# A change to a kernel

A Trainium2 kernel in Tile. Each change is traced through the code before it is run; then its result is given, and at the end why.

## The inputs

From the reference program:

~~~python
D_MODEL = 2048
BATCH = 1
SEQ = 256
DEPTH = 1
SB_HEADS = 16
SB_HEAD_DIM = 128
SB_BLOCK = 128
GDN_HEADS = 16
GDN_K_DIM = 128
GDN_V_DIM = 128
GDN_CONV = 4
GDN_CHUNK = 64
D_FF = -(-8 * D_MODEL // (3 * 256)) * 256
EPS = 1e-6
D_SB = SB_HEADS * SB_HEAD_DIM
D_GDN_K = GDN_HEADS * GDN_K_DIM
D_GDN_V = GDN_HEADS * GDN_V_DIM
D_GDN_QKV = 2 * D_GDN_K + D_GDN_V
IN_SPLITS = (D_SB, D_SB, D_SB, D_GDN_QKV, D_GDN_V, GDN_HEADS, GDN_HEADS, D_MODEL, D_MODEL)
IN_OFFSETS = tuple(int(o) for o in np.cumsum(IN_SPLITS)[:-1])
D_IN = int(sum(IN_SPLITS))
kernel_name = 'hybrid_stickbreak_gdn_adaln_block'
_drawn_inputs = setup_inputs
def setup_inputs(seed: int = 0) -> dict:
    key = jax.random.key(seed)
    ks = jax.random.split(key, 20)
    f32 = jnp.float32
    nrm = lambda k, shape, s: jax.random.normal(k, shape, f32) * s
    gain = lambda k, shape: 1.0 + 0.02 * jax.random.normal(k, shape, f32)
    dt = jnp.exp(jax.random.uniform(ks[10], (DEPTH, GDN_HEADS), f32, np.log(1e-3), np.log(1e-1)))
    return {
        'x': nrm(ks[0], (BATCH, SEQ, D_MODEL), 1.0),
        'c': nrm(ks[1], (BATCH, D_MODEL), 1.0),
        'w_mod': nrm(ks[2], (DEPTH, D_MODEL, 6 * D_MODEL), 0.5 * D_MODEL ** -0.5),
        'b_mod': nrm(ks[3], (DEPTH, 6 * D_MODEL), 0.02),
        'norm1_w': gain(ks[4], (DEPTH, D_MODEL)),
        'w_in': nrm(ks[5], (DEPTH, D_MODEL, D_IN), D_MODEL ** -0.5),
        'q_norm_w': gain(ks[6], (DEPTH, SB_HEAD_DIM)),
        'k_norm_w': gain(ks[7], (DEPTH, SB_HEAD_DIM)),
        'conv_w': nrm(ks[8], (DEPTH, GDN_CONV, D_GDN_QKV), GDN_CONV ** -0.5),
        'a_log': jnp.log(jax.random.uniform(ks[9], (DEPTH, GDN_HEADS), f32, 1.0, 16.0)),
        'dt_bias': dt + jnp.log(-jnp.expm1(-dt)),
        'o_norm_w': gain(ks[11], (DEPTH, GDN_V_DIM)),
        'p_a': nrm(ks[12], (DEPTH, D_SB, D_MODEL), D_SB ** -0.5),
        'p_b': nrm(ks[13], (DEPTH, D_GDN_V, D_MODEL), D_GDN_V ** -0.5),
        'w_out': nrm(ks[14], (DEPTH, D_MODEL, D_MODEL), D_MODEL ** -0.5),
        'norm2_w': gain(ks[15], (DEPTH, D_MODEL)),
        'w_gate': nrm(ks[16], (DEPTH, D_MODEL, D_FF), D_MODEL ** -0.5),
        'w_up': nrm(ks[17], (DEPTH, D_MODEL, D_FF), D_MODEL ** -0.5),
        'w_down': nrm(ks[18], (DEPTH, D_FF, D_MODEL), D_FF ** -0.5),
    }
def setup_inputs(seed=0):
    import zlib
    import numpy as np
    out = dict(_drawn_inputs(seed))
    spreads = {}
    factors = {'b_mod': 2.701,
     'norm1_w': 8.0,
     'q_norm_w': 22.054,
     'k_norm_w': 21.933,
     'a_log': 2.87,
     'o_norm_w': 8.0,
     'norm2_w': 8.0}
    for name, (base, spread) in spreads.items():
        noise = np.random.default_rng([zlib.crc32(name.encode()), seed]).standard_normal(out[name].shape)
        drawn = base * np.exp(spread * noise) if base else spread * noise
        out[name] = __import__('jax').numpy.asarray(drawn.astype(out[name].dtype))
    for name, factor in factors.items():
        out[name] = (out[name] * factor).astype(out[name].dtype)
    return out
~~~

## The kernel

This version passes the check below. Parts that the changes do not touch are left out, as marked.

~~~python
from collections import deque
from contextlib import ExitStack
import numpy as np
import concourse.bass as bass
import concourse.tile as tile
from concourse import mybir
F32 = mybir.dt.float32
F32R = mybir.dt.float32r
AF = mybir.ActivationFunctionType
ALU = mybir.AluOpType
AX = mybir.AxisListType
PSUM = bass.MemoryType.PSUM
P = 128
D = 2048
T = 256
NB = T // P
KT = D // P
H = 16
HG = 4
NG = H // HG
# ... lines 21 to 39 stand in the diff
OFF_GQ, OFF_GK, OFF_GV = 6144, 8192, 10240
OFF_Z, OFF_BA, OFF_GA, OFF_GB = 12288, 14336, 14368, 16416
def shape_constants():
    r = np.arange(P)[:, None]
    c = np.arange(P)[None, :]
    q = np.arange(64)[None, :]
# ... lines 46 to 57 left out
class Job:
    def __init__(self, w, c0, act, done, kt=KT, chan=False, pump=2, hooks=None, before=None, tag="acc", kb=0):
        self.w, self.c0, self.act, self.done = w, c0, act, done
        self.kt, self.chan, self.pump = kt, chan, pump
        self.hooks = hooks or {}
        self.before = before
        self.tag, self.kb = tag, kb
def body(tc, cst, x, c, w_mod, b_mod, norm1_w, w_in, q_norm_w, k_norm_w, conv_w, a_log, dt_bias,
# ... lines 66 to 71 left out
    cp = ctx.enter_context(tc.tile_pool(name="cp", bufs=1))
    wp = ctx.enter_context(tc.tile_pool(name="wp", bufs=1))
    big = ctx.enter_context(tc.tile_pool(name="big", bufs=6))
    ps = ctx.enter_context(tc.tile_pool(name="ps", bufs=4, space=PSUM))
    def bank(name, tag="ms"):
        return ps.tile([P, 512], F32, tag=tag, name=name)
    def s16(name, dt=F32):
        return big.tile([P, 16, T], dt, tag="s16", name=name)
    def mm(o, lhsT, rhs, start=True, stop=True):
        nc.tensor.matmul(o, lhsT=lhsT, rhs=rhs, start=start, stop=stop, skip_group_check=True)
    def tt(o, a, b, op):
        nc.vector.tensor_tensor(out=o, in0=a, in1=b, op=op)
    def stt(o, a, s, b, op0, op1, **kw):
        nc.vector.scalar_tensor_tensor(out=o, in0=a, scalar=s, in1=b, op0=op0, op1=op1, **kw)
    def act(o, i, f, **kw):
        nc.scalar.activation(out=o, in_=i, func=f, **kw)
    def f32(t):
        return t.bitcast(F32)
    cs = cp.tile([P, 8 * P + 64 * len(LEVELS)], F32, name="cs")
    nc.sync.dma_start(out=cs, in_=cst)
    ident, ones, triU, triL, negtriL, negones, maskS, m1 = (cs[:, i * P:(i + 1) * P] for i in range(8))
# ... lines 93 to 95 left out
        nc.scalar.copy(out=rmask[:, i], in_=m)
    triUr, negtriLr, negonesr, onesr = (rmask[:, i] for i in range(4))
    xm = [m.bitcast(mybir.dt.uint32) for m in xmask]
    def tr(o, i):
        nc.tensor.transpose(o, i, ident)
# ... lines 101 to 116 left out
    qkw = cp.tile([P, 2], F32, name="qkw")
# ... lines 118 to 121 left out
    def rsqrt(o, i):
        nc.gpsimd.tensor_tensor(out=o, in0=i, in1=half[:, 0:o.shape[-1]], op=ALU.pow)
    def mod_steps(i, acc, tag, width, bufs):
# ... lines 125 to 128 left out
        tiles = {}
# ... lines 130 to 135 left out
        for n, (k, j) in enumerate(parts):
# ... lines 137 to 140 left out
            yield
    def mod_cols(acc, o):
        for j in range(2):
            b = bank("pb_mod")
            for i in range(8):
                k = 8 * j + i
                mm(b[:, i * 64:(i + 1) * 64], acc[:, k * P:(k + 1) * P], ones[:, 0:64])
            nc.vector.tensor_copy(out=o[:, 8 * j:8 * j + 8], in_=b[:, 0:512:64])
            yield
    def mod_bcast(acc, o, pool):
        for j in range(4):
            sl = slice(j * 512, (j + 1) * 512)
            hi = pool.tile([P, 512], F32R, tag="c2", name="bch", bufs=4)
            lo = pool.tile([P, 512], F32R, tag="c2", name="bcl", bufs=4)
            nc.scalar.copy(out=hi, in_=acc[:, sl])
            tt(lo, acc[:, sl], f32(hi), ALU.subtract)
            yield
            b = bank("pb_bc")
            mm(b, onesr, hi, True, False)
            mm(b, onesr, lo, False, True)
# ... lines 161 to 166 stand in the diff
        credit[0] = min(credit[0] + n, 3.0) if n < 100 else n
        n = int(credit[0])
        credit[0] -= n
        while n > 0 and chains:
            try:
                next(chains[0])
                n -= 1
# ... lines 174 to 179 stand in the diff
    def pump_bg(n=1):
        while n > 0 and background and "tp" in tph:
            try:
                next(background[0])
                n -= 1
            except StopIteration:
                background.popleft()
    guard = []
    def order():
        if ORD:
            g = tc.manual_schedule(engines={getattr(mybir.EngineType, e) for e in ORD})
            g.__enter__()
            guard.append(g)
    def unorder():
        while guard:
            guard.pop().__exit__(None, None, None)
    def run_jobs(jobs, bg_every=0, outer=(), bg_from=0):
        steps = [(j, q) for group in outer for q in range(group[0].kt // 2) for j in group]
        n_outer = len(steps)
        steps += [(j, q) for j in jobs for q in range(j.kt // 2)]
        ns = len(steps)
        raws, splits = {}, {}
        def load(n):
            j, q = steps[n]
# ... lines 204 to 252 stand in the diff
                        mm(acc[b], ah[:, ka, s], wl[:, kk], False, last)
                if n < n_outer and sums:
# ... lines 255 to 261 stand in the diff
            if q == j.kt // 2 - 1:
                j.done(acc)
    tps_cm = tc.tile_pool(name="tps", bufs=1, reuse_waits="tile")
    tps = tps_cm.__enter__()
    acc01 = big.tile([P, 2, D], F32, tag="s16", name="acc01")
    accb = big.tile([P, 2, D], F32, tag="s16", name="accb")
    nc.gpsimd.memset(acc01, 0.0)
    nc.sync.dma_start(out=acc01[0:1, 0], in_=b_mod[D:2 * D].rearrange("(o d) -> o d", o=1))
    nc.sync.dma_start(out=acc01[0:1, 1], in_=b_mod[0:D].rearrange("(o d) -> o d", o=1))
    mcols = cp.tile([P, 4, KT], F32, name="mcols")
    pieces = ((0, 4), (4, 4), (8, 4), (12, 2), (14, 2))
    def u_sums(pi):
        k0, kn = pieces[pi]
        c0, cn = k0 * P, kn * P
        kg = 4 // kn
        for g in range(KT // kg):
            t = tps.tile([P, 2, kg, cn], F32, tag="smod", name="smod", bufs=9)
            for n, v0 in enumerate((D, 0)):
# ... lines 280 to 300 left out
    for _ in range(8):
# ... lines 302 to 316 left out
    cwv = cw.rearrange("p a b -> p (a b)")
# ... lines 318 to 326 left out
    for j in range(KT // 2):
        pt = bank("pb_u")
# ... lines 329 to 332 left out
        nc.scalar.copy(out=xT[:, 2 * j:2 * j + 2], in_=pt.rearrange("p (a t) -> p a t", t=T))
    wbah = tps.tile([P, KT, 32], F32R, name="wbah")
    wbal = tps.tile([P, KT, 32], F32R, name="wbal")
    nc.scalar.copy(out=wbah, in_=wba)
# ... lines 337 to 340 left out
    def u_piece(pi):
        k0, kn = pieces[pi]
        for _ in sums.pop():
# ... lines 344 to 346 left out
        for k in range(k0, k0 + kn, 2):
            for i in range(2):
                act(xT[:, k + i], xT[:, k + i], AF.Identity, scale=mcols[:, 0, k + i:k + i + 1],
                    bias=mcols[:, 1, k + i:k + i + 1])
# ... lines 351 to 360 left out
    beta = cp.tile([P, NB, H], F32, name="beta")
    gt = cp.tile([P, NB, H], F32, name="gt")
    gth = cp.tile([P, NB, H], F32R, name="gth")
    gtl = cp.tile([P, NB, H], F32R, name="gtl")
    egc = cp.tile([P, NB, H], F32, name="egc")
    edec = cp.tile([P, H], F32, name="edec")
    def gdn_scalars():
        baT = cp.tile([32, T], F32, name="baT")
        nc.vector.tensor_copy(out=baT, in_=pba[0][0:32, 0:T])
        pt = bank("pb_ba2")
# ... lines 371 to 379 left out
        nc.vector.reciprocal(out=beta, in_=gs[:, 0])
        y = gs[:, 1]
        tt(y, ba[:, :, 16:32], adt[:, 1:2, :].to_broadcast([P, NB, H]), ALU.add)
        act(gs[:, 2], y, AF.Abs)
        act(gs[:, 2], gs[:, 2], AF.Exp, scale=-1.0)
        act(gs[:, 2], gs[:, 2], AF.Ln, bias=1.0)
        stt(gs[:, 3], y, 0.0, gs[:, 2], ALU.max, ALU.add)
        act(ea, adt[:, 0], AF.Exp)
        stt(gt, gs[:, 3], -1.0, ea.unsqueeze(1).to_broadcast([P, NB, H]), ALU.mult, ALU.mult)
        nc.scalar.copy(out=gth, in_=gt)
        tt(gtl, gt, f32(gth), ALU.subtract)
        pg = bank("pb_g")
        mm(pg[:, 0:32], triU, gt.rearrange("p a b -> p (a b)"))
        mm(pg[:, 32:48], triL, gt[:, 0])
        act(egc, pg[:, 0:32].rearrange("p (a b) -> p a b", b=H), AF.Exp)
        act(edec, pg[:, 32:48], AF.Exp)
    def bc(v, n=P):
        return v.unsqueeze(2).to_broadcast([P, v.shape[1], n])
    def mid(v, n):
# ... lines 399 to 423 stand in the diff
        sysv = lambda t: t.rearrange("p (s n) -> p s n", n=P)
        bv, L, Dm, attT = (sysv(wA[:, i]) for i in range(4))
        U, Tm = (sysv(wB[:, i]) for i in range(2))
        tp = tph["tp"]
        obp = tph["obp"]
        X = wB[:, 2, 0:512].rearrange("p (s n) -> p s n", n=64)
        u0 = four(wB[:, 2, 512:1024])
        u0e = four(wB[:, 3, 0:512])
        k0 = four(wB[:, 3, 512:1024])
        rr = tp.tile([P, 2, 16], F32, tag="rr", name="rr", bufs=2)
        r = rr[:, 1]
        rq, rk = r[:, 0:8], r[:, 8:16]
        co = tp.tile([P, 3, 8], F32, tag="co", name="co", bufs=2)
        brk, nbrk2, bge = co[:, 0], co[:, 1], co[:, 2, 0:4]
        sso = tp.tile([P, 4, 8], F32, tag="sso", name="sso", bufs=2)
        flat = lambda t: t.rearrange("p s n -> p (s n)")
        h2 = lambda n, dt=F32: four(tp.tile([P, 512], dt, tag="h2", name=n, bufs=H2))
        level = [0, 0]
# ... lines 442 to 625 stand in the diff
        tph["tp"] = tph["cm"].__enter__()
        tph["obp"] = big.tile([P, NB, D], F32, tag="s16", name="obp")
        gdn_scalars()
    part = []
    def park(i):
        def done(acc):
            if not part:
                part.append(big.tile([P, 4, 2, 512], F32, tag="s16", name="part"))
            for n in range(2):
                nc.scalar.copy(out=part[0][:, i, n], in_=acc[n])
        return done
    jobs = []
    outer = ([], [])
    for g in range(NG):
        tl = {}
        def begin(tl=tl):
            if "tp" not in tph:
                return
            while len(chains) > 1:
# ... lines 645 to 647 left out
        for i, n in enumerate("qkv"):
            def done(acc, tl=tl, n=n, i=i, g=g, begin=begin):
                if g == 0 and n == "q":
                    open_phase()
                    begin()
                conv_done(tl[n], i * 4 + g, part[0][:, i] if g == 1 else None)(acc)
                if n == "v":
                    chains.append(gdn_chain(g, tl["q"], tl["k"], tl["v"]))
            c0 = (OFF_GQ, OFF_GK, OFF_GV)[i] + g * 512
            tag = "ms" if n == "v" else "acc"
            piece_hook = lambda lo, hi: {k0: (lambda pi=pi: u_piece(pi)) for pi, (k0, _) in enumerate(pieces)
                                         if n == "q" and lo <= k0 < hi}
            bf = begin if i == 0 else None
            if g == 0:
                outer[1].append(Job(w_in, c0, uact, done, chan=True, pump=0, before=bf, tag=tag, hooks=piece_hook(8, 16)))
            elif g == 1:
                outer[0].append(Job(w_in, c0, uact, park(i), kt=8, chan=True, pump=0, tag=tag, hooks=piece_hook(0, 8)))
                jobs.append(Job(w_in, c0, uact, done, kt=8, kb=8, chan=True, pump=PUMP_G2, before=bf))
            else:
                jobs.append(Job(w_in, c0, uact, done, chan=True, pump=PUMP_G2 if g == 2 else PUMP_GL, before=bf))
    oa = {}
    def sb_chain(g, qs, ks, vs):
        if g == 0:
            oa["h"], oa["l"] = s16("oah", F32R), s16("oal", F32R)
            tc.keep_in_program_order(nc.scalar.preload_act_table_set("natural_log_exp_and_others"))
        tp = tph["tp"]
        w = big.tile([P, 4, 1024], F32, tag="s16", name="sbw")
        qT, kT = (w[:, i].rearrange("p (h t) -> p h t", h=HG) for i in range(2))
# ... lines 676 to 759 stand in the diff
            while len(chains) > 1:
                pump(1)
            for i, n in enumerate("qkv"):
                tl[n] = tph["tp"].tile([P, NB, 512], F32, tag=f"t4{i}", name=f"s{n}", bufs=2)
        for i, n in enumerate("qkv"):
            def done(acc, tl=tl, n=n, g=g):
                for b in range(NB):
                    nc.scalar.copy(out=tl[n][:, b], in_=acc[b])
                if n == "v":
                    chains.append(sb_chain(g, tl["q"], tl["k"], tl["v"]))
            jobs.append(Job(w_in, (OFF_SBQ, OFF_SBK, OFF_SBV)[i] + g * 512, uact, done, pump=PUMP_S if g else PUMP_GL,
                            before=begin if i == 0 else None))
    def mod_col_task(i, slot):
        acc = tph["tp"].tile([P, D], F32, tag="macc", name="macc", bufs=1)
        yield from mod_steps(i, acc, "mraw", 1024, 2)
        yield from mod_cols(acc, mcols[:, slot])
    background.append(mod_col_task(3, 3))
    background.append(mod_col_task(4, 2))
    st = {}
    def z_done(n):
        def done(acc):
            for b in range(NB):
                if n < NZ:
                    zs = tph["tp"].tile([P, 512], F32, tag="h2", name="zs", bufs=H2)
                else:
                    zs = tq.tile([P, 512], F32, tag="c2", name="zs", bufs=4)
                act(zs, acc[b], AF.Silu)
                d = tph["obp"][:, b, n * 512:(n + 1) * 512]
                tt(d, d, zs, ALU.mult)
            if n >= NZ:
                z_turn(n)
        return done
    for n in range(NZ):
        jobs.append(Job(w_in, OFF_Z + n * 512, uact, z_done(n), pump=PUMP_GA, hooks={14: drain} if n == NZ - 1 else None))
    def ga_begin():
        st["ga"] = big.tile([P, NB, D], F32, tag="s16", name="ga")
    def ga_done(n):
        def done(acc):
            for b in range(NB):
                act(st["ga"][:, b, n * 512:(n + 1) * 512], acc[b], AF.Sigmoid)
# ... lines 800 to 810 left out
    def pa_done(n):
        def done(acc):
            for b in range(NB):
                d = st["ga"][:, b, n * 512:(n + 1) * 512]
                tt(d, acc[b], d, ALU.mult)
# ... lines 816 to 818 left out
    def split_out(o_h, o_l, pt, k0, b, scale=None):
# ... lines 820 to 827 left out
    def transpose_chain(src, o_h, o_l, k0, scale=None):
        for b in range(NB):
            pt = bank("pb_tr")
# ... lines 831 to 845 left out
    def gb_done(n):
        def done(acc):
            for b in range(NB):
                act(st["gb"][:, b, n * 512:(n + 1) * 512], acc[b], AF.Sigmoid)
# ... lines 850 to 855 left out
    def pb_done(n):
        def done(acc):
            for b in range(NB):
                d = st["gb"][:, b, n * 512:(n + 1) * 512]
                tt(d, acc[b], d, ALU.mult)
                tt(d, d, st["ga"][:, b, n * 512:(n + 1) * 512], ALU.add)
            chains.append(transpose_chain(lambda b: st["gb"][:, b, n * 512:(n + 1) * 512], st["mh"], st["ml"], n * 4))
# ... lines 863 to 867 left out
        acc = tq.tile([P, D], F32, tag="macc2", name="macc2", bufs=1)
        yield from mod_steps(i, acc, "mraw", 1024, 2)
# ... lines 870 to 877 left out
        def done(acc):
            for b in range(NB):
                sl = slice(n * 512, (n + 1) * 512)
                t = tq.tile([P, 512], F32, tag="c2", name="wt2", bufs=4)
                tt(t, acc[b], st["g1"][:, sl], ALU.mult)
                hd = st["h"][:, b, sl]
                tt(hd, hd, t, ALU.add)
                act(t, hd, AF.Square, accum_out=ss[:, 2, b * 4 + n:b * 4 + n + 1])
# ... lines 886 to 901 left out
        one = cp.tile([P, 2], F32, name="one")
# ... lines 903 to 923 left out
    for part, (f0, nf) in enumerate(((0, 6), (6, 5))):
        def half_begin(part=part):
# ... lines 926 to 944 left out
            def done(acc):
                st["sg"] = []
                for b in range(NB):
                    t = tq.tile([P, 512], F32, tag="sg", name="sg", bufs=4)
                    act(t, acc[b], AF.Silu)
                    st["sg"].append(t)
            return done
        def up_done(f):
            def done(acc):
                sg = st["sg"]
                for b in range(NB):
                    tt(sg[b], acc[b], sg[b], ALU.mult)
                fh, fl = FF(st["fb"], 0), FF(st["fb"], 1)
                chains.append(transpose_chain(lambda b: sg[b], fh, fl, f * 4))
# ... lines 959 to 963 left out
        def dn_begin(part=part):
# ... lines 965 to 967 left out
            def done(acc):
                sl = slice(n * 512, (n + 1) * 512)
                for b in range(NB):
                    t = tq.tile([P, 512], F32, tag="c2", name="dt", bufs=4)
                    tt(t, acc[b], st["g2"][:, sl], ALU.mult)
                    hd = st["h"][:, b, sl]
                    tt(hd, hd, t, ALU.add)
                    if part:
                        nc.sync.dma_start(out=out[b * P:(b + 1) * P, sl], in_=hd)
# ... lines 977 to 989 left out
def kernel(**inputs):
# ... lines 991 to 995 left out
    for name, a in feed:
        arrays[f"in_{name}"] = a
        args.append(nc.dram_tensor(f"in_{name}", a.shape, mybir.dt.from_np(a.dtype), kind="ExternalInput").ap())
# ... lines 999 to 1003 left out
~~~

## The check

Each version is built for the chip and then run in the instruction-level simulator with its race detector on. The run must end, and the outputs must be finite and agree with the reference within bounds. A version can fail by a data race, a semaphore race, a deadlock, NaN or inf, wrong values, a read of memory that it has not written, or a refusal by the build. The simulator fills memory that was never written with NaN and refuses most reads of bytes that still belong to an earlier tile. Tile gives a tile its slot at its first write; tiles of one tag take their slots in the order in which the code first writes them, while other ready work may be reordered; a deadlock over slots is found when the kernel is built.

## Change 1, to the kernel above

~~~diff
--- before.py
+++ after.py
@@ -21,19 +21,23 @@
 DFF = 5632
 EPS = 1e-6
 RAWS = 6
-PUMP_G2 = 1.4
-PUMP_GL = 1.1
+PUMP_G2 = 1.15
+PUMP_GL = 1.0
 PUMP_S = 1.0
-PUMP_GA = 1.6
-NZ = 2
+PUMP_GA = 1.1
+NZ = 3
 BGF = 120
-AHEAD = 2
 H2 = 5
 F_G = 1
 F_BV = 1
-ORD = ("PE","Activation","DVE")
-MID = 1
+ORD = ("PE", "Activation", "DVE")
 ORD2 = 0
+HOP = 4
+LAG = 6
+SBR = 18
+CGAP = 2
+SPA = 2
+SPB = 3
 LEVELS = (2, 4, 8, 16, 32)
 ISD = float(128 ** -0.5)
 OFF_SBQ, OFF_SBK, OFF_SBV = 0, 2048, 4096
@@ -161,6 +165,13 @@
             nc.scalar.copy(out=o[:, sl], in_=b)
             yield
     chains = deque()
+    convs = deque()
+    def pump_conv():
+        if convs:
+            try:
+                next(convs[0])
+            except StopIteration:
+                convs.popleft()
     tph = {}
     credit = [0.0]
     def pump(n):
@@ -174,6 +185,8 @@
             except StopIteration:
                 chains.popleft()
     def drain():
+        while convs:
+            pump_conv()
         while chains:
             pump(1000)
     background = deque()
@@ -204,49 +217,63 @@
             r = wp.tile([P, 2, 512], F32, tag="raw", name="raw", bufs=RAWS)
             nc.sync.dma_start(out=r, in_=j.w[j.kb * P + q * 256:j.kb * P + (q + 1) * 256, j.c0:j.c0 + 512].rearrange("(k p) n -> p k n", p=P))
             raws[n] = r
-        def split(n):
-            r = raws.pop(n)
+        def split_hi(n):
             wh = wp.tile([P, 2, 512], F32R, tag="wh", name="wh", bufs=3)
+            nc.scalar.copy(out=wh, in_=raws[n])
+            splits[n] = (wh,)
+        def split_lo(n):
             wl = wp.tile([P, 2, 512], F32R, tag="wl", name="wl", bufs=3)
-            nc.scalar.copy(out=wh, in_=r)
-            tt(wl, r, f32(wh), ALU.subtract)
+            wh = splits[n][0]
+            tt(wl, raws.pop(n), f32(wh), ALU.subtract)
             splits[n] = (wh, wl)
         for n in range(min(RAWS - 1, ns)):
             load(n)
-        for n in range(AHEAD):
-            split(n)
+        split_hi(0)
+        split_lo(0)
         tick = 0
         for n, (j, q) in enumerate(steps):
             if n + RAWS - 1 < ns:
                 load(n + RAWS - 1)
             if n == n_outer and (outer or ORD2):
                 order()
-            if not MID and n + AHEAD < ns:
-                split(n + AHEAD)
+            if n == n_outer and outer:
+                split_hi(n + 1)
+                split_lo(n + 1)
             if q == 0:
                 if j.before:
                     j.before()
                 j.acc = [bank("acc", j.tag) for _ in range(2)]
             wh, wl = splits.pop(n)
             acc = j.acc
+            own = outer and n >= n_outer
+            def beat(t):
+                if own:
+                    if t == SPA and n + 2 < ns:
+                        split_hi(n + 2)
+                    if t == SPB and n + 2 < ns:
+                        split_lo(n + 2)
+                    pump_conv()
+                    pump(j.pump)
+            if not own and n + 1 < ns and n + 1 not in splits:
+                split_hi(n + 1)
+                split_lo(n + 1)
             for kk in range(2):
-                if MID and kk and n + AHEAD < ns:
-                    split(n + AHEAD)
                 k = q * 2 + kk
                 if k in j.hooks:
                     j.hooks[k]()
                 ah, al = j.act()
                 ka = j.kb + k
                 first, last = k == 0, k == j.kt - 1
-                if j.chan:
-                    for cb in range(4):
-                        o = acc[cb // 2][:, (cb % 2) * T:(cb % 2 + 1) * T]
-                        s = slice(cb * P, (cb + 1) * P)
-                        mm(o, wh[:, kk, s], ah[:, ka], first and cb % 2 == 0, False)
-                        mm(o, wh[:, kk, s], al[:, ka], False, False)
-                        mm(o, wl[:, kk, s], ah[:, ka], False, last)
-                else:
-                    for b in range(NB):
+                for b in range(2):
+                    beat(2 * kk + b)
+                    if j.chan:
+                        for cb in (2 * b, 2 * b + 1):
+                            o = acc[b][:, (cb % 2) * T:(cb % 2 + 1) * T]
+                            s = slice(cb * P, (cb + 1) * P)
+                            mm(o, wh[:, kk, s], ah[:, ka], first and cb % 2 == 0, False)
+                            mm(o, wh[:, kk, s], al[:, ka], False, False)
+                            mm(o, wl[:, kk, s], ah[:, ka], False, last)
+                    else:
                         s = slice(b * P, (b + 1) * P)
                         mm(acc[b], ah[:, ka, s], wh[:, kk], first, False)
                         mm(acc[b], al[:, ka, s], wh[:, kk], False, False)
@@ -255,7 +282,8 @@
                     next(sums[0], None)
                     if tick % 3 == 0:
                         next(sums[0], None)
-                pump(j.pump)
+                if not own:
+                    pump(j.pump)
                 tick += 1
                 if bg_every and tick >= bg_from and tick % bg_every == 0:
                     pump_bg()
@@ -399,25 +427,55 @@
         return v.unsqueeze(1).to_broadcast([P, n, v.shape[1]])
     def four(b):
         return b.rearrange("p (h n) -> p h n", h=4)
+    def conv_chain(acc, dst, blk, part):
+        for i in range(2 if part is not None else 0):
+            tt(part[:, i], acc[i], part[:, i], ALU.add)
+            yield
+            yield
+        src = [(acc if part is None else (part[:, 0], part[:, 1]))[cb // 2][:, (cb % 2) * T:(cb % 2 + 1) * T] for cb in range(4)]
+        w = lambda cb, tap: cwv[:, tap * 48 + blk * 4 + cb:tap * 48 + blk * 4 + cb + 1]
+        act(dst[:, 0], src[0], AF.Copy, scale=w(0, 3))
+        yield
+        for cb in range(4):
+            if cb < 3:
+                act(dst[:, cb + 1], src[cb + 1], AF.Copy, scale=w(cb + 1, 3))
+            for tap in (2, 1, 0):
+                s = 3 - tap
+                d = dst[:, cb, s:]
+                stt(d, src[cb][:, :T - s], w(cb, tap), d, ALU.mult, ALU.add)
+                yield
+            for _ in range(CGAP):
+                yield
+            if cb % 2:
+                act(dst[:, cb - 1:cb + 1], dst[:, cb - 1:cb + 1], AF.Silu)
     def conv_done(dst, blk, part=None):
-        def done(acc):
-            if part is not None:
-                for i in range(2):
-                    tt(part[:, i], acc[i], part[:, i], ALU.add)
-                acc = [part[:, i] for i in range(2)]
-            for cb in range(4):
-                ch = blk * 4 + cb
-                src = acc[cb // 2][:, (cb % 2) * T:(cb % 2 + 1) * T]
-                d = dst[:, cb]
-                w = lambda tap: cwv[:, tap * 48 + ch:tap * 48 + ch + 1]
-                act(d, src, AF.Copy, scale=w(3))
-                for tap in (2, 1, 0):
-                    s = 3 - tap
-                    stt(d[:, s:], src[:, :T - s], w(tap), d[:, s:], ALU.mult, ALU.add)
-            act(dst, dst, AF.Silu)
-        return done
-    GDN_ORDER = ("K0 D0 K1 KK0 D1 T0 V0 X0 KK1 Q0 T1 X0 V1 Q0 A0 X0 X1 Q0 Q1 B0 X0 X1 A1 Q0 Q1 B1 X0 X1 . Q0 Q1 . "
-                 "Y0 X1 . W0 Q1 . U0 X1 . S0 Q1 . S1 Y1 O0 . W1 R1 . U1 . . O1 . E1").split()
+        return lambda acc: convs.append(conv_chain(acc, dst, blk, part))
+    def gdn_slots():
+        at = {"K0": 1, "K1": 4, "D0": 5, "KK0": 7, "D1": 11, "KK1": 13}
+        fill = {"T0": 10, "T1": 14, "A0": 16, "B0": 22, "A1": 26, "B1": 32, "V0": 40, "V1": 44}
+        out = [(t, o) for o, t in {**at, **fill}.items()] + [(0, "G0"), (6, "G1")]
+        for i in range(5):
+            out += [(13 + 2 * HOP * i, "X0"), (13 + 2 * HOP * i + HOP, "Q0"),
+                    (13 + LAG + 2 * HOP * i, "X1"), (13 + LAG + 2 * HOP * i + HOP, "Q1")]
+        b = 13 + 10 * HOP
+        out += [(b, "Y0"), (b + HOP, "W0"), (b + LAG, "Y1"), (b + LAG + HOP, "W1"), (b + 2 * HOP, "U0"), (b + 3 * HOP, "S0"),
+                (b + 3 * HOP + 1, "O0"), (b + 4 * HOP, "S1"), (b + 4 * HOP + 1, "R1"), (b + 5 * HOP, "U1"), (b + 6 * HOP, "O1"),
+                (b + 6 * HOP + 4, "E1")]
+        return sorted(out)
+    def paced(slots, step):
+        todo = {}
+        for t, o in slots:
+            todo.setdefault(t, []).append(o)
+        posts = {}
+        t = 0
+        while todo or posts:
+            for f in posts.pop(t, ()):
+                f()
+            for o in todo.pop(t, ()):
+                for dt, f in step(o[:-1], int(o[-1])):
+                    posts.setdefault(t + dt, []).append(f)
+            t += 1
+            yield
     def gdn_chain(g, qT, kT, vT):
         hs = slice(g * HG, (g + 1) * HG)
         wA, wB = (big.tile([P, 4, 1024], F32, tag="s16", name=f"gw{i}") for i in range(2))
@@ -442,184 +500,198 @@
         H64 = slice(0, 64)
         L64 = slice(64, 128)
         hold = {}
-        def gates(c):
-            Gh, Gl = h2("Gh", F32R), h2("Gl", F32R)
-            for h in range(HG):
-                hh = g * HG + h
-                if F_G:
-                    act(Gh[:, h], triL, AF.Copy, scale=f32(gth)[:, c, hh:hh + 1])
-                    act(Gl[:, h], triL, AF.Copy, scale=f32(gtl)[:, c, hh:hh + 1])
-            if not F_G:
-                tt(Gh, mid(triL, HG), bc(f32(gth)[:, c, hs]), ALU.mult)
-                tt(Gl, mid(triL, HG), bc(f32(gtl)[:, c, hs]), ALU.mult)
-            hold["G", c] = Gh, Gl
+        ph = lambda b, h: b[:, h * P:(h + 1) * P]
+        sub = lambda b, h: b[:, h * 64:(h + 1) * 64]
+        y64 = lambda b: b.rearrange("p (y n) -> p y n", n=64)
         def step(op, c):
             ts = slice(c * P, (c + 1) * P)
             s4 = slice(c * HG, (c + 1) * HG)
             sys = range(c * HG, (c + 1) * HG)
-            lo4 = slice(c * 256, (c + 1) * 256)
-            ph = lambda b, h: b[:, h * P:(h + 1) * P]
+            if op == "G":
+                Gh, Gl = hold["G", c] = h2("Gh", F32R), h2("Gl", F32R)
+                if not F_G:
+                    def dve(o, gx):
+                        return lambda: tt(o, mid(triL, HG), bc(f32(gx)[:, c, hs]), ALU.mult)
+                    return [(1, dve(Gh, gth)), (2, dve(Gl, gtl))]
+                def part(h):
+                    hh = g * HG + h
+                    def f():
+                        act(Gh[:, h], triL, AF.Copy, scale=f32(gth)[:, c, hh:hh + 1])
+                        act(Gl[:, h], triL, AF.Copy, scale=f32(gtl)[:, c, hh:hh + 1])
+                    return f
+                return [(1 + h, part(h)) for h in range(HG)]
             if op in "KT":
                 src, n0 = (kT, 8) if op == "K" else (qT, 0)
                 b = bank("pb_" + op)
                 for h in range(HG):
                     tr(ph(b, h), src[:, h, ts])
-                if op == "K" and c == 0:
-                    nc.scalar.copy(out=k0, in_=four(b))
-                j = h2("sqj")
-                for h in range(HG):
-                    n = n0 + c * HG + h
-                    act(j[:, h], ph(b, h), AF.Square, accum_out=rr[:, 0, n:n + 1])
                 n4 = slice(n0 + c * HG, n0 + (c + 1) * HG)
-                nc.vector.tensor_scalar(out=rr[:, 0, n4], in0=rr[:, 0, n4], scalar1=EPS, scalar2=None, op0=ALU.add)
-                rsqrt(r[:, n4], rr[:, 0, n4])
-                if op == "K":
-                    tt(brk[:, s4], beta[:, c, hs], rk[:, s4], ALU.mult)
-                    stt(nbrk2[:, s4], brk[:, s4], -1.0, rk[:, s4], ALU.mult, ALU.mult)
-                    if c:
-                        tt(bge, nbrk2[:, 4:8], egc[:, 1, hs], ALU.mult)
-            elif op == "D":
+                def squares():
+                    if op == "K" and c == 0:
+                        nc.scalar.copy(out=k0, in_=four(b))
+                    j = h2("sqj")
+                    for h in range(HG):
+                        n = n0 + c * HG + h
+                        act(j[:, h], ph(b, h), AF.Square, accum_out=rr[:, 0, n:n + 1])
+                def root():
+                    nc.vector.tensor_scalar(out=rr[:, 0, n4], in0=rr[:, 0, n4], scalar1=EPS, scalar2=None, op0=ALU.add)
+                    rsqrt(r[:, n4], rr[:, 0, n4])
+                def coef():
+                    if op == "K":
+                        tt(brk[:, s4], beta[:, c, hs], rk[:, s4], ALU.mult)
+                        stt(nbrk2[:, s4], brk[:, s4], -1.0, rk[:, s4], ALU.mult, ALU.mult)
+                        if c:
+                            tt(bge, nbrk2[:, 4:8], egc[:, 1, hs], ALU.mult)
+                return [(1, squares), (3, root), (5, coef)]
+            if op == "D":
                 Gh, Gl = hold.pop(("G", c))
                 b = bank("pb_d")
                 mm(b, triUr, Gh, True, False)
                 mm(b, triUr, Gl, False, True)
-                act(Dm[:, s4], four(b), AF.Exp)
-                if c == 0:
-                    gates(1)
-            elif op == "V":
+                return [(1, lambda: act(Dm[:, s4], four(b), AF.Exp))]
+            if op == "V":
+                while convs:
+                    pump_conv()
                 b = bank("pb_v")
                 for h in range(HG):
                     tr(ph(b, h), vT[:, h, ts])
-                if F_BV:
-                    for h in range(HG):
-                        act(bv[:, c * HG + h], ph(b, h), AF.Copy, scale=brk[:, c * HG + h:c * HG + h + 1])
-                else:
-                    tt(bv[:, s4], four(b), bc(brk[:, s4]), ALU.mult)
-            elif op == "KK":
+                def scale():
+                    if F_BV:
+                        for h in range(HG):
+                            act(bv[:, c * HG + h], ph(b, h), AF.Copy, scale=brk[:, c * HG + h:c * HG + h + 1])
+                    else:
+                        tt(bv[:, s4], four(b), bc(brk[:, s4]), ALU.mult)
+                return [(1, scale)]
+            if op == "KK":
                 b = bank("pb_kk")
                 for h in range(HG):
                     mm(ph(b, h), kT[:, h, ts], kT[:, h, ts])
-                for h, s in enumerate(sys):
-                    stt(L[:, s], ph(b, h), nbrk2[:, s:s + 1], Dm[:, s], ALU.mult, ALU.mult)
                 te, to = Tm[:, s4, 0:P:2], Tm[:, s4, 1:P:2]
-                tt(te, L[:, s4, 0:P:2], mid(m1[:, 0:P:2], 4), ALU.mult)
-                nc.scalar.copy(out=to, in_=mid(ident[:, 1:P:2], 4))
-                tt(te, te, mid(ident[:, 0:P:2], 4), ALU.add)
-                nc.vector.transpose(out=flat(U[:, s4]), in_=flat(Tm[:, s4]))
-            elif op == "A":
-                att = (u0e, u0)[c]
+                def lower():
+                    for h, s in enumerate(sys):
+                        stt(L[:, s], ph(b, h), nbrk2[:, s:s + 1], Dm[:, s], ALU.mult, ALU.mult)
+                    nc.scalar.copy(out=to, in_=mid(ident[:, 1:P:2], 4))
+                def first():
+                    tt(te, L[:, s4, 0:P:2], mid(m1[:, 0:P:2], 4), ALU.mult)
+                    tt(te, te, mid(ident[:, 0:P:2], 4), ALU.add)
+                return [(1, lower), (2, first), (3, lambda: nc.vector.transpose(out=flat(U[:, s4]), in_=flat(Tm[:, s4])))]
+            if op == "A":
                 b = bank("pb_qk")
                 for h in range(HG):
                     mm(ph(b, h), qT[:, h, ts], kT[:, h, ts])
-                tt(att, four(b), Dm[:, s4], ALU.mult)
-            elif op == "B":
-                att = (u0e, u0)[c]
+                return [(1, lambda: tt((u0e, u0)[c], four(b), Dm[:, s4], ALU.mult))]
+            if op == "B":
                 b = bank("pb_at")
                 for h in range(HG):
-                    tr(ph(b, h), att[:, h])
-                tt(attT[:, s4], four(b), mid(triU, HG), ALU.mult)
-            elif op in "XQ":
+                    tr(ph(b, h), (u0e, u0)[c][:, h])
+                return [(1, lambda: tt(attT[:, s4], four(b), mid(triU, HG), ALU.mult))]
+            if op in "XQ":
                 li = level[c]
                 s = LEVELS[li]
                 odd = U[:, s4].rearrange("p y (b t s) -> p y b t s", t=2, s=s)[:, :, :, 1, :]
                 b = bank("pb_" + op)[:, 0:256]
                 if op == "X":
                     for h, y in enumerate(sys):
-                        mm(b[:, h * 64:(h + 1) * 64].rearrange("p (b s) -> p b s", s=s), L[:, y], odd[:, h])
-                    nc.scalar.copy(out=X[:, s4], in_=b.rearrange("p (y n) -> p y n", n=64))
-                else:
-                    for h, y in enumerate(sys):
-                        mm(b[:, h * 64:(h + 1) * 64], Tm[:, y], X[:, y])
+                        mm(sub(b, h).rearrange("p (b s) -> p b s", s=s), L[:, y], odd[:, h])
+                    return [(1, lambda: nc.scalar.copy(out=X[:, s4], in_=y64(b)))]
+                for h, y in enumerate(sys):
+                    mm(sub(b, h), Tm[:, y], X[:, y])
+                level[c] += 1
+                def update():
                     nc.vector.copy_predicated(out=odd, mask=xm[li].rearrange("p (b s) -> p b s", s=s).unsqueeze(1)
                                               .to_broadcast([P, 4, 64 // s, s]),
                                               data=b.rearrange("p (y b s) -> p y b s", y=4, s=s))
-                    if s < 32:
-                        nc.vector.transpose(out=flat(Tm[:, s4]), in_=flat(U[:, s4]))
-                    level[c] += 1
-            elif op == "Y":
+                turn = [(2, lambda: nc.vector.transpose(out=flat(Tm[:, s4]), in_=flat(U[:, s4])))] if s < 32 else []
+                return [(1, update)] + turn
+            if op == "Y":
                 b = bank("pb_X")
                 for h, y in enumerate(sys):
                     mm(b[H64, h * 64:(h + 1) * 64], L[L64, y, H64], U[L64, y, L64])
-                nc.scalar.copy(out=X[H64, s4], in_=b[H64, 0:256].rearrange("p (y n) -> p y n", n=64))
-                b = bank("pb_t")
+                bt = bank("pb_t")
                 for h, y in enumerate(sys):
-                    nc.tensor.transpose(b[H64, h * 64:(h + 1) * 64], U[H64, y, H64], ident[H64, H64])
-                nc.vector.tensor_copy(out=Tm[H64, s4, H64], in_=b[H64, 0:256].rearrange("p (y n) -> p y n", n=64))
-            elif op == "W":
+                    nc.tensor.transpose(bt[H64, h * 64:(h + 1) * 64], U[H64, y, H64], ident[H64, H64])
+                def take():
+                    nc.scalar.copy(out=X[H64, s4], in_=y64(b[H64, 0:256]))
+                    nc.vector.tensor_copy(out=Tm[H64, s4, H64], in_=y64(bt[H64, 0:256]))
+                return [(1, take)]
+            if op == "W":
                 b = bank("pb_Q")
                 for h, y in enumerate(sys):
                     mm(b[H64, h * 64:(h + 1) * 64], Tm[H64, y, H64], X[H64, y])
-                nc.scalar.copy(out=U[H64, s4, L64], in_=b[H64, 0:256].rearrange("p (y n) -> p y n", n=64))
-            elif (op, c) == ("U", 0):
+                return [(1, lambda: nc.scalar.copy(out=U[H64, s4, L64], in_=y64(b[H64, 0:256])))]
+            if (op, c) == ("U", 0):
                 b = bank("pb_u0")
                 for h in range(HG):
                     mm(ph(b, h), U[:, h], bv[:, h])
-                tt(u0e, four(b), bc(edec[:, hs]), ALU.mult)
-                nc.scalar.copy(out=u0, in_=four(b))
-            elif (op, c) == ("S", 0):
+                def take():
+                    tt(u0e, four(b), bc(edec[:, hs]), ALU.mult)
+                    nc.scalar.copy(out=u0, in_=four(b))
+                return [(1, take)]
+            if (op, c) == ("S", 0):
                 b = bank("pb_s")
                 for h in range(HG):
                     mm(ph(b, h), k0[:, h], u0e[:, h])
                 hold["S"] = S = h2("S")
-                nc.scalar.copy(out=S, in_=four(b))
-            elif (op, c) == ("O", 0):
+                return [(1, lambda: nc.scalar.copy(out=S, in_=four(b)))]
+            if (op, c) == ("O", 0):
                 b = bank("pb_o0")
                 for h in range(HG):
                     mm(ph(b, h), attT[:, h], u0[:, h])
-                j = h2("sqj")
-                for h in range(HG):
-                    act(j[:, h], ph(b, h), AF.Square, accum_out=sso[:, 0, h:h + 1])
-                nc.scalar.copy(out=obp[:, 0, g * 512:(g + 1) * 512], in_=b)
-            elif (op, c) == ("S", 1):
+                def take():
+                    j = h2("sqj")
+                    for h in range(HG):
+                        act(j[:, h], ph(b, h), AF.Square, accum_out=sso[:, 0, h:h + 1])
+                    nc.scalar.copy(out=obp[:, 0, g * 512:(g + 1) * 512], in_=b)
+                return [(2, take)]
+            if (op, c) == ("S", 1):
                 b = bank("pb_ks")
                 for h in range(HG):
                     mm(ph(b, h), kT[:, h, P:], hold["S"][:, h])
-                t1 = h2("t1")
-                tt(t1, four(b), bc(bge), ALU.mult)
-                tt(bv[:, HG:], bv[:, HG:], t1, ALU.add)
-            elif op == "R":
+                def take():
+                    t1 = h2("t1")
+                    tt(t1, four(b), bc(bge), ALU.mult)
+                    tt(bv[:, HG:], bv[:, HG:], t1, ALU.add)
+                return [(1, take)]
+            if op == "R":
                 b = bank("pb_qs")
                 for h in range(HG):
                     mm(ph(b, h), qT[:, h, P:], hold["S"][:, h])
                 hold["o"] = o1 = h2("o1")
-                tt(o1, four(b), bc(egc[:, 1, hs]), ALU.mult)
-            elif (op, c) == ("U", 1):
+                return [(2, lambda: tt(o1, four(b), bc(egc[:, 1, hs]), ALU.mult))]
+            if (op, c) == ("U", 1):
                 b = bank("pb_u1")
                 for h in range(HG):
                     mm(ph(b, h), U[:, HG + h], bv[:, HG + h])
                 hold["u1"] = u1 = h2("u1")
-                nc.scalar.copy(out=u1, in_=four(b))
-            elif (op, c) == ("O", 1):
+                return [(1, lambda: nc.scalar.copy(out=u1, in_=four(b)))]
+            if (op, c) == ("O", 1):
                 b = bank("pb_o1")
                 for h in range(HG):
                     mm(ph(b, h), attT[:, HG + h], hold["u1"][:, h])
                 o1 = hold["o"]
-                tt(o1, four(b), o1, ALU.add)
-                j = h2("sqj")
-                for h in range(HG):
-                    act(j[:, h], o1[:, h], AF.Square, accum_out=sso[:, 0, HG + h:HG + h + 1])
-            elif op == "E":
+                def squares():
+                    j = h2("sqj")
+                    for h in range(HG):
+                        act(j[:, h], o1[:, h], AF.Square, accum_out=sso[:, 0, HG + h:HG + h + 1])
+                return [(1, lambda: tt(o1, four(b), o1, ALU.add)), (3, squares)]
+            assert op == "E"
+            def scales():
                 tt(sso[:, 1], sso[:, 0], rq, ALU.mult)
                 tt(sso[:, 1], sso[:, 1], rq, ALU.mult)
                 nc.vector.tensor_scalar(out=sso[:, 1], in0=sso[:, 1], scalar1=1.0 / (128 * 128), scalar2=EPS,
                                         op0=ALU.mult, op1=ALU.add)
                 rsqrt(sso[:, 2], sso[:, 1])
-                stt(sso[:, 3], sso[:, 2], ISD, rq, ALU.mult, ALU.mult)
-                dst0, dst1 = (obp[:, i, g * 512:(g + 1) * 512] for i in range(2))
-                o1 = hold["o"]
-                for h in range(HG):
-                    sl = slice(h * P, (h + 1) * P)
+            dst0, dst1 = (obp[:, i, g * 512:(g + 1) * 512] for i in range(2))
+            o1 = hold["o"]
+            def apply(h):
+                sl = slice(h * P, (h + 1) * P)
+                def f():
                     act(dst0[:, sl], dst0[:, sl], AF.Copy, scale=sso[:, 3, h:h + 1])
                     act(dst1[:, sl], o1[:, h], AF.Copy, scale=sso[:, 3, HG + h:HG + h + 1])
-            else:
-                raise ValueError(op)
-        gates(0)
-        yield
-        yield
-        for o in GDN_ORDER:
-            if o != ".":
-                step(o[:-1], int(o[-1]))
-            yield
+                return f
+            return [(1, scales), (4, lambda: stt(sso[:, 3], sso[:, 2], ISD, rq, ALU.mult, ALU.mult))] + \
+                [(5 + h, apply(h)) for h in range(HG)]
+        yield from paced(gdn_slots(), step)
     def open_phase():
         tps_cm.__exit__(None, None, None)
         tph["cm"] = tc.tile_pool(name="tpa", bufs=1, reuse_waits="tile")
@@ -676,84 +748,85 @@
         rest = w[:, 2:4].rearrange("p a b -> p (a b)")
         s8 = tp.tile([P, 2, 16], F32, tag="rr", name="s8", bufs=2)
         h2 = lambda n, dt=F32: tp.tile([P, 512], dt, tag="h2", name=n, bufs=H2)
-        for i, t in enumerate((qs, ks)):
-            for b in range(NB):
-                j = h2("sqj")
-                for h in range(HG):
-                    n = i * 8 + b * HG + h
-                    act(j[:, h * P:(h + 1) * P], t[:, b, h * P:(h + 1) * P], AF.Square, accum_out=s8[:, 0, n:n + 1])
-            yield
-        nc.vector.tensor_scalar(out=s8[:, 0], in0=s8[:, 0], scalar1=1.0 / P, scalar2=EPS, op0=ALU.mult, op1=ALU.add)
-        rsqrt(s8[:, 1], s8[:, 0])
-        yield
-        def scale(i, b):
-            t = (qs, ks)[i]
-            n = i * 8 + b * HG
-            tt(four(t[:, b]), four(t[:, b]), bc(s8[:, 1, n:n + HG]), ALU.mult)
-        order = ((0, 0), (1, 0), (0, 1), (1, 1))
-        scale(*order[0])
-        yield
-        for n, (i, b) in enumerate(order):
-            if n < 3:
-                scale(*order[n + 1])
-            yield
-            t, o = ((qs, qT), (ks, kT))[i]
-            pt = bank("pb_sq")
-            for h in range(HG):
-                tr(pt[:, h * P:(h + 1) * P], t[:, b, h * P:(h + 1) * P])
-            act(o[:, :, b * P:(b + 1) * P], four(pt), AF.Copy, scale=qkw[:, i:i + 1])
-            yield
         W3 = T + P
         hold = {}
-        def logits(h):
-            par = h % 2
-            z = bank("pb_z")
-            mm(z[:, 0:T], kT[:, h, 0:P], qT[:, h, :])
-            mm(z[:, T:W3], kT[:, h, P:T], qT[:, h, P:T])
-            zz = z[:, 0:W3]
-            SP = rest[:, par * W3:(par + 1) * W3]
-            ls = rest[:, (2 + par) * W3:(3 + par) * W3]
-            a = h2("a")[:, 0:W3]
-            act(a, zz, AF.Abs)
-            act(a, a, AF.Exp, scale=-1.0)
-            act(a, a, AF.Ln, bias=1.0)
-            stt(SP, zz, 0.0, a, ALU.max, ALU.add)
-            dsp = SP.rearrange("p (b t) -> p b t", b=3)[:, 0:3:2, :]
-            tt(dsp, dsp, mid(maskS, 2), ALU.mult)
-            stt(ls, zz, 0.0, a, ALU.min, ALU.subtract)
-            SPh = h2("SPh", F32R)[:, 0:W3]
-            SPl = h2("SPl", F32R)[:, 0:W3]
-            nc.scalar.copy(out=SPh, in_=SP)
-            tt(SPl, SP, f32(SPh), ALU.subtract)
-            hold["s", h] = SPh, SPl, ls
-        def after(h):
-            SPh, SPl, ls = hold.pop(("s", h))
-            pa_ = bank("pb_af")
-            mm(pa_[:, 0:W3], negtriLr, SPh, True, False)
-            mm(pa_[:, 0:W3], negtriLr, SPl, False, False)
-            mm(pa_[:, P:T], negonesr, SPh[:, T:W3], False, False)
-            mm(pa_[:, P:T], negonesr, SPl[:, T:W3], False, True)
-            wt = h2("wt")[:, 0:W3]
-            tt(wt, pa_[:, 0:W3], ls, ALU.add)
-            act(wt, wt, AF.Exp)
-            dw = wt.rearrange("p (b t) -> p b t", b=3)[:, 0:3:2, :]
-            tt(dw, dw, mid(maskS, 2), ALU.mult)
-            hold["w", h] = wt
-        def values(h):
+        order = ((0, 0), (1, 0), (0, 1), (1, 1))
+        def step(op, h):
+            if op == "N":
+                i, b = order[h]
+                t = (qs, ks)[i]
+                n4 = slice(i * 8 + b * HG, i * 8 + (b + 1) * HG)
+                def squares():
+                    j = h2("sqj")
+                    for k in range(HG):
+                        n = i * 8 + b * HG + k
+                        act(j[:, k * P:(k + 1) * P], t[:, b, k * P:(k + 1) * P], AF.Square, accum_out=s8[:, 0, n:n + 1])
+                def root():
+                    nc.vector.tensor_scalar(out=s8[:, 0, n4], in0=s8[:, 0, n4], scalar1=1.0 / P, scalar2=EPS,
+                                            op0=ALU.mult, op1=ALU.add)
+                    rsqrt(s8[:, 1, n4], s8[:, 0, n4])
+                return [(1, squares), (3, root), (6, lambda: tt(four(t[:, b]), four(t[:, b]), bc(s8[:, 1, n4]), ALU.mult))]
+            if op == "T":
+                i, b = order[h]
+                t, o = ((qs, qT), (ks, kT))[i]
+                pt = bank("pb_sq")
+                for k in range(HG):
+                    tr(pt[:, k * P:(k + 1) * P], t[:, b, k * P:(k + 1) * P])
+                return [(1, lambda: act(o[:, :, b * P:(b + 1) * P], four(pt), AF.Copy, scale=qkw[:, i:i + 1]))]
+            if op == "Z":
+                par = h % 2
+                z = bank("pb_z")
+                mm(z[:, 0:T], kT[:, h, 0:P], qT[:, h, :])
+                mm(z[:, T:W3], kT[:, h, P:T], qT[:, h, P:T])
+                zz = z[:, 0:W3]
+                SP = rest[:, par * W3:(par + 1) * W3]
+                ls = rest[:, (2 + par) * W3:(3 + par) * W3]
+                def one():
+                    hold["a"] = a = h2("a")[:, 0:W3]
+                    act(a, zz, AF.Abs)
+                    act(a, a, AF.Exp, scale=-1.0)
+                    act(a, a, AF.Ln, bias=1.0)
+                def two():
+                    stt(SP, zz, 0.0, hold["a"], ALU.max, ALU.add)
+                    dsp = SP.rearrange("p (b t) -> p b t", b=3)[:, 0:3:2, :]
+                    tt(dsp, dsp, mid(maskS, 2), ALU.mult)
+                def three():
+                    SPh = h2("SPh", F32R)[:, 0:W3]
+                    nc.scalar.copy(out=SPh, in_=SP)
+                    stt(ls, zz, 0.0, hold["a"], ALU.min, ALU.subtract)
+                    hold["s", h] = [SPh, None, ls]
+                def four_():
+                    hold["s", h][1] = SPl = h2("SPl", F32R)[:, 0:W3]
+                    tt(SPl, SP, f32(hold["s", h][0]), ALU.subtract)
+                return [(1, one), (3, two), (5, three), (6, four_)]
+            if op == "A":
+                SPh, SPl, ls = hold.pop(("s", h))
+                pa_ = bank("pb_af")
+                mm(pa_[:, 0:W3], negtriLr, SPh, True, False)
+                mm(pa_[:, 0:W3], negtriLr, SPl, False, False)
+                mm(pa_[:, P:T], negonesr, SPh[:, T:W3], False, False)
+                mm(pa_[:, P:T], negonesr, SPl[:, T:W3], False, True)
+                def one():
+                    hold["w", h] = wt = h2("wt")[:, 0:W3]
+                    tt(wt, pa_[:, 0:W3], ls, ALU.add)
+                def three():
+                    dw = hold["w", h].rearrange("p (b t) -> p b t", b=3)[:, 0:3:2, :]
+                    tt(dw, dw, mid(maskS, 2), ALU.mult)
+                return [(1, one), (2, lambda: act(hold["w", h], hold["w", h], AF.Exp)), (4, three)]
+            assert op == "O"
             wt = hold.pop(("w", h))
             po = bank("pb_oa")
             hc = slice(h * P, (h + 1) * P)
             mm(po[:, 0:T], vs[:, 0, hc], wt[:, 0:T], True, False)
             mm(po[:, P:T], vs[:, 1, hc], wt[:, T:W3], False, True)
             hh = g * HG + h
-            nc.scalar.copy(out=oa["h"][:, hh], in_=po[:, 0:T])
-            tt(oa["l"][:, hh], po[:, 0:T], f32(oa["h"][:, hh]), ALU.subtract)
-        for n in range(HG + 1):
-            for f, h, gap in ((logits, n, 3), (values, n - 1, 2), (after, n, 2)):
-                if 0 <= h < HG:
-                    f(h)
-                    for _ in range(gap):
-                        yield
+            return [(1, lambda: nc.scalar.copy(out=oa["h"][:, hh], in_=po[:, 0:T])),
+                    (2, lambda: tt(oa["l"][:, hh], po[:, 0:T], f32(oa["h"][:, hh]), ALU.subtract))]
+        slots = [(2 * n, f"N{n}") for n in range(4)] + [(9 + 2 * n, f"T{n}") for n in range(4)]
+        for h in range(HG):
+            z = 19 + SBR * h
+            slots += [(z, f"Z{h}"), (z + 10, f"A{h}"), (z + 17, f"O{h}")]
+        yield from paced(sorted(slots), step)
     for g in range(NG):
         tl = {}
         def begin(tl=tl):
~~~

### Trace

1. Hunks in order.
 - Constants: PUMP values change, NZ goes 2 to 3, AHEAD and MID are removed, and HOP, LAG, SBR, CGAP, SPA, SPB are added.
 - `convs`, `pump_conv`: a new queue. `drain` empties it first.
 - `run_jobs`: `split` becomes `split_hi` and `split_lo` (tags `wh`, `wl`, 3 slots each). Past `n_outer`, splitting, conv and chain work run in `beat`, four times per step.
 - `conv_done`: no longer emits the convolution. It appends `conv_chain`, which reads the PSUM tiles `acc` later.
 - `gdn_slots`, `paced`: a timetable replaces GDN_ORDER. Evacuations become delayed closures.
 - `gdn_chain` steps: rewritten in that form (tags `ms`, `h2`).
 - `sb_chain`: the same, with ops N, T, Z, A, O.

2. Renamed values. Does `splits[n]` always hold a pair when popped? `split_lo` stores `(wh, wl)`, and each owned step splits n+2 at beats 2 and 3. Step `n_outer` is split by step `n_outer - 1` (`if not own and n + 1 < ns and n + 1 not in splits`). Step `n_outer + 1` is split by the line under `if n == n_outer and outer`. Every pop therefore finds both halves.

3. Which PSUM tiles are alive at the border? Pool `ps` has bufs=4, and tags `acc` and `ms` take 4 banks each, all 8. Group `outer[1]` holds g=0 q, k, v with tag "ms" only for v. So q and k occupy 2 + 2 = all four `acc` slots, and v occupies two `ms` slots. Their last steps are `n_outer-3`, `-2`, `-1`, after which `j.done(acc)` runs.

4. Who reads those four banks? Before, `done` emitted all the ACT and DVE reads on the spot, ahead of the next job's matmuls. Now `return lambda acc: convs.append(...)` emits none. Does anything advance `convs` before step `n_outer`? Outer steps have `own` false, so `beat` does nothing there. `begin` loops on `while len(chains) > 1`, and only the g=0 chain is queued. Its left-out lines 645 to 647 are untouched by the diff, and `convs` is new. The first pump is therefore beat 0 of step `n_outer`.

5. Step `n_outer` is the first entry of `jobs`: g=1 q, kt=8, kb=8, default tag `acc`. It calls `j.acc = [bank("acc", j.tag) for _ in range(2)]`. After beat 0, `mm(o, wh[:, kk, s], ah[:, ka], first and cb % 2 == 0, False)` is the first write of the new acc[0]. It needs a slot while all four still have readers later in the code. This alone need not hang, since those readers sit on ACT and DVE and may run while PE waits. The question is whether they can all get through.

6. The conv of g=0 q (`part` None), one `next` per beat:
 - call 1: ACT dst[0] from src[0].
 - call 2: ACT dst[1] from src[1], and DVE tap 2 of cb 0.
 - calls 3, 4: taps 1, 0 of cb 0.
 - calls 5, 6: CGAP = 2.
 - calls 7, 8, 9: DVE taps 2, 1, 0 of cb 1.
 - calls 10, 11: gap; calls 12 to 14: cb 2; 15, 16: gap; 17 to 19: cb 3.
 src[0] and src[1] lie in bank acc[0] of that job, so its last reader is call 9, made at owned beat 8, which is beat 0 of step `n_outer + 2`. Bank acc[1] is last read at call 19, beat 18. The k job's conv comes behind it in the queue, so its banks are free later still. The earliest release among the four slots is call 9.

7. What lies on DVE and ACT before call 9? At step `n_outer`, `split_hi(n + 2)` takes the third `wh` slot, with n and n+1 in the others. The slot of `n_outer - 1` is freed by outer matmuls that PE has ahead of it, so this one goes through. At step `n_outer + 1`, beat 2 (global 6), `split_hi` writes `wh` for `n_outer + 3`, a fourth tile. It needs the slot of step `n_outer`, freed only by that step's matmuls. At beat 3 (global 7) `split_lo` does `tt(wl, raws.pop(n), f32(wh), ALU.subtract)` for the same index, before that beat's `pump_conv`. Calls 8 and 9 come after it in code on DVE.

8. Might DVE take calls 8 and 9 first? `order()` runs at `n == n_outer` with `ORD = ("PE", "Activation", "DVE")`, opening `tc.manual_schedule` over these three engines before all of this. The name and the string list say that the three keep the written order from there on. The vector queue is also strict FIFO once issued, as the Trainium skill states on its PSUM page. So DVE stays behind the `wl` write.

9. The cycle:
 - PE's first matmul of step `n_outer` waits for an `acc` slot, which needs call 9 on DVE.
 - DVE stands at `split_lo(n_outer + 3)`, which needs that index's `wh` from ACT and a `wl` slot of step `n_outer`.
 - ACT stands at `split_hi(n_outer + 3)`, which needs the `wh` slot of step `n_outer`.
 - Both slots are released by the matmuls of step `n_outer` on PE.
 Nothing breaks it. Were acc[0] to get through, acc[1], first written after beat 1, would need call 19 at beat 18, against the same split limit at beats 6 and 7.

10. Could another pump empty `convs` early? `V0` does `while convs: pump_conv()`, but its slot is 40, and pumping at 1.15 per beat, that point comes around beat 35, far after beat 8. `drain` comes at the end of the z jobs. Neither helps.

11. Remaining places, briefly. The new `V` empties `convs` before reading `vT`. K reads `kT` from slot 1 while k's conv is queued second: about 19 calls pass for q first, so `tr(ph(b, h), src[:, h, ts])` at slot 1 would come before `kT` is written in code. That would be a read of unwritten bytes, also serious. Both faults exist at the first owned steps, but the slot cycle is found while the kernel is built, before any read can run. The `h2` tag (5 slots) and the `sb_chain` timetable come later and are not reached.

12. Weighing. The unwritten `kT` read in step 11 would show in the simulator. The slot cycle in step 9 holds on every order that keeps the three engines as written, and it is met at the build. The forecast is a deadlock over the `acc` slots at the first owned step.

Verdict before the run: it deadlocks (chance of passing: 6 in 100).

### Result

The version deadlocked.

~~~text
DeadlockException: Deadlock detected!
Tile wm3_2_3423 (needed by I-3424, InstDMACopy from kernel.py::137) is waiting for a slot of tag 'mraw' of pool 'wp' (bufs=2); all of that tag's slots are held by wm3_0_3326, wm3_1_3328.
Tile macc_6178 (needed by I-6179, InstMemset from kernel.py::130) is waiting for a slot of tag 'macc' (without tag= or offset=, a tile's tag is its name) of pool 'tpa' (bufs=1); all of that tag's slots are held by macc_3323.
Tile acc_1776 (needed by I-1786, InstMatmult from kernel.py::85) is waiting for a slot of tag 'acc' (without tag= or offset=, a tile's tag is its name) of pool 'ps' (bufs=4); all of that tag's slots are held by acc_845, acc_846, acc_896, acc_897.
Tile raw_2040 (needed by I-2041, InstDMACopy from kernel.py::218) is waiting for a slot of tag 'raw' (without tag= or offset=, a tile's tag is its name) of pool 'wp' (bufs=6); all of that tag's slots are held by raw_1705, raw_1735, raw_1765, raw_1835, raw_1906, raw_1964.
If the tiles on a line above must be live at the same time, raise bufs= for their tag or give some of them another tag.
  line 1073, in kernel: with tile.TileContext(nc) as tc:
~~~

## Trying a fix

Step 9 of the trace found this fault: `acc_1776` is the bank of the first owned matmul, and `acc_845`, `acc_846`, `acc_896`, `acc_897` are the q and k banks of g=0. Their readers must be emitted before `order()`, which also mends the `kT` read of step 11.

~~~diff
--- before.py
+++ after.py
@@ -235,4 +235,7 @@
             if n + RAWS - 1 < ns:
                 load(n + RAWS - 1)
+            if n == n_outer and outer:
+                while convs:
+                    pump_conv()
             if n == n_outer and (outer or ORD2):
                 order()
~~~

All three g=0 convolutions are now written before the first owned step, so its `acc` slots come free and K0 reads finished `kT`. Counted on, `V0` of g=0 falls near owned beat 36 and empties the q and k convs of g=1; the later k convs end near beats 134 and 230, before their chains start at 144 and 240. The timetable's `h2` and `ms` counts stay within 5 and 4. Left-out lines that rest on `NZ = 3` remain the main risk. Chance of passing: 81 in 100.

The patched version passed the check.

The run confirms that pumping `convs` empty at `n_outer` cures the fault and leaves no second one that the check finds; it was not run on a chip. It does not prove the beat counts. "must be emitted before `order()`" is too strong: before the first owned matmul would do. The owners of the four banks are likely, not named by the message. The g=0 convolutions give up their beat-by-beat pacing among the owned steps, v's without need. K still rests on the timetable for `kT`.

## Why change 1 failed

Under a fixed engine order, a write that waits for a slot needs that slot's last readers written ahead of it, or at least ahead of everything on their own engines that depends on it. The rule comes from the code and the message. Before the change, `done` wrote every convolution read on the spot, so no reader of an outer job's bank could fall behind the next job's matmuls.

On a chip. The build stops while the instructions are being ordered, so no program exists and nothing reaches a chip.

The trace in hindsight. The forecast was right; steps 4 to 6 decided it: all four 'acc' slots have readers emitted too late.

Step 9: "ACT stands at `split_hi(n_outer + 3)`" is false. With credit 1.15 per beat, K0's `squares` come at beat 2 and read a bank whose transposes stand behind the waiting matmul, so ACT already stands there, likely. Likewise "DVE stands at `split_lo(n_outer + 3)`" is false: `root`, at beat 4, comes first. The message lists no 'wh' tile.

Step 11: "about 19 calls pass for q first" is short: 21 yields plus the ending call make 22, so k starts at beat 22. Its claim that the `h2` tag comes "later" and is "not reached" is false: G0 writes `Gh` and `Gl`, both of tag `h2`, from beat 1 on.

Step 8 took the enforced order partly from a name; the result bears it out. Step 11's second fault, K0 transposing `kT` before k's conv writes it, was not run alone; the patched version lacks it, since `convs` is emptied before the first owned step.

To carry over. When a change defers the reads of tiles into a queue, count the tag's slots at the next first write. Then check, under a fixed engine order, that every last reader of the slot which that write must take is written before the waiting write, or on its own engine before anything that depends on it.
